# A change to a kernel

A Trainium2 kernel in raw Bass. Each change is traced through the code before it is run; then its result is given, and at the end why.

## The inputs

From the reference program:

~~~python
D_MODEL = 1024
BATCH = 1
SEQ = 1024
DEPTH = 1
GLA_HEADS = 4
GLA_DK = 64
GLA_DV = 128
GLA_RANK = 16
GLA_GATE_TEMP = 16.0
GLA_CHUNK = 64
GLA_WIDTH = GLA_HEADS * GLA_DV
DIFF_HEADS = 4
DIFF_DH = 64
DIFF_DV = 2 * DIFF_DH
DIFF_WIDTH = DIFF_HEADS * DIFF_DV
Q_BLOCK = 128
MIX_WIDTH = GLA_WIDTH + DIFF_WIDTH
REL_BUCKETS = 32
REL_MAX_DIST = 128
D_FF = 2816
CONV_WIDTH = 3
N_MOD = 6
EPS = 1e-6
IN_SIZES = (
    GLA_HEADS * GLA_DK,
    GLA_HEADS * GLA_DK,
    GLA_WIDTH,
    GLA_WIDTH,
    GLA_RANK,
    GLA_RANK,
    DIFF_HEADS * 2 * DIFF_DH,
    DIFF_HEADS * 2 * DIFF_DH,
    DIFF_WIDTH,
)
IN_TOTAL = sum(IN_SIZES)
_first_inputs = first_inputs
_narrow_inputs = first_inputs
DEPTH_2 = 2
GRID_W = 64
CTX_LEN = 256
MIX_WIDTH_2 = D_MODEL
S5_WIDTH = (3 * MIX_WIDTH_2) // 4
FNET_WIDTH = MIX_WIDTH_2 - S5_WIDTH
S5_H = 16
S5_GROUPS = S5_WIDTH // S5_H
S5_P = 64
FNET_GROUPS = 4
FNET_GW = FNET_WIDTH // FNET_GROUPS
POOL_WIDTH = MIX_WIDTH_2 // 2
CONV_K = 3
def setup_inputs(seed=0):
    out = dict(first_inputs(seed))
    for name, value in second_inputs(seed + 1).items():
        if name != "x":
            out[name + "_2"] = value
    return out
def setup_inputs(seed=0):
    import zlib
    import numpy as np
    out = dict(_drawn_inputs(seed))
    spreads = {}
    factors = {'diff_lambda_q1': 30.656,
     'diff_lambda_q2': 8.0,
     'ctx_2': 64.0,
     'c_ctx_2': 64.0,
     'norm_g_2': 8.0,
     'ada_b_2': 3.869,
     's5_lam_re_2': 64.0,
     's5_lam_im_2': 37.728,
     's5_log_step_2': 58.92,
     's5_b_re_2': 49.072,
     's5_b_im_2': 43.24,
     's5_c_re_2': 53.624,
     's5_c_im_2': 50.536,
     's5_d_2': 7.824,
     's5_glu_w_2': 2.905,
     's5_glu_b_2': 42.532,
     'pool_scale_2': 41.186,
     'final_g_2': 8.005}
    for name, (base, spread) in spreads.items():
        noise = np.random.default_rng([zlib.crc32(name.encode()), seed]).standard_normal(out[name].shape)
        drawn = base * np.exp(spread * noise) if base else spread * noise
        out[name] = __import__('jax').numpy.asarray(drawn.astype(out[name].dtype))
    for name, factor in factors.items():
        out[name] = (out[name] * factor).astype(out[name].dtype)
    return out
~~~

## The kernel

This version passes the check below. Parts that the changes do not touch are left out, as marked.

~~~python
import numpy as np
import concourse.bass as bass
from concourse import mybir
from contextlib import ExitStack
F32 = mybir.dt.float32
F32R = mybir.dt.float32r
ACT = mybir.ActivationFunctionType
ALU = mybir.AluOpType
P = 128
D = 1024
L = 1024
KD = D // P
# ... lines 13 to 27 left out
S5W = 768
K5 = S5W // P
GROUPS = 48
SH = 16
SP_ = 64
CT = 8
NC5 = LS // CT
NCTX = LC // CT
NLAT = L // CT
GB = 6
# ... lines 38 to 63 left out
def in_pairs(engine, n, body, after_first=lambda: None):
# ... lines 65 to 85 left out
        self.hi = [ctx.enter_context(nc.sbuf_tensor(f"w_hi{s}", [P, D], F32R)) for s in range(2)]
        self.lo = [ctx.enter_context(nc.sbuf_tensor(f"w_lo{s}", [P, D], F32R)) for s in range(2)]
        self.loaded = [ctx.enter_context(nc.semaphore(f"w_loaded{s}")) for s in range(2)]
# ... lines 89 to 98 left out
def project(nc, st, name, weights, n, kb, rhs_hi, rhs_lo, tokens, evacuator, evacuate, store=None, before=(), beside=None, stats=None,
            after=None, ahead=(), tail=None, late=False, early=0, vector_low=False, warm=0, open_gate=None):
# ... lines 101 to 116 left out
            def load(i):
                if i >= 2:
                    sp.wait_ge(st.split, base + i - 1)
                sp.dma_start(st.staged[i % 2][:, 0:widths[i]], units[i]).then_inc(st.loaded[i % 2], 16)
# ... lines 121 to 308 left out
    st.ready = len(ahead)
    st.late = late
    st.loads = [loads[0] + 16 * ((n + 1) // 2), loads[1] + 16 * (n // 2)]
# ... lines 312 to 318 left out
        self.nc, self.st, self.n, self.inputs, self.places = nc, st, n, inputs, places
# ... lines 320 to 410 left out
class PairInputs:
    KH = KD // 2
    def __init__(self, nc, g, ctx, name, norm, t1, t2, t3, hi, lo, strips_done):
        self.nc, self.norm, self.t1, self.t2, self.t3 = nc, norm, t1, t2, t3
        self.hi, self.lo, self.strips_done = hi, lo, strips_done
        self.t4 = (hi[:, 0:self.KH, BANK:L], lo[:, 0:self.KH, BANK:L])
        self.rise = ctx.enter_context(nc.sbuf_tensor(f"{name}_rise", [P, self.KH], F32))
        self.formed = ctx.enter_context(nc.semaphore(f"{name}_formed"))
        self.high_ready = ctx.enter_context(nc.semaphore(f"{name}_high"))
        self.low_ready = ctx.enter_context(nc.semaphore(f"{name}_low"))
    def products(self):
        hi, lo, half = self.hi, self.lo, self.KH
# ... lines 423 to 425 left out
        v, half, of = self.nc.vector, self.KH, self.norm.scaled_half
# ... lines 427 to 437 left out
        half, of = self.KH, self.norm.scaled_half
# ... lines 439 to 446 left out
        to = (self.t2, self.t1, self.t3, self.t4)[which]
        of = self.norm.scaled_half(0, self.KH) if which == 3 else to[2]
        self.nc.scalar.copy(to[0], of).then_inc(self.high_ready, 1)
    def low_of(self, dve, which):
        to, at = {2: (self.t2, 1), 3: (self.t3, 3), 1: (self.t1, 2), 4: (self.t4, 4)}[which]
# ... lines 452 to 455 left out
        of = self.norm.scaled_half(0, self.KH) if which == 4 else to[2]
# ... lines 457 to 460 left out
def odd_mixer(nc, g, st, x, rhs_hi, rhs_lo, y, work, before, inputs, ahead, open_gate, spilled):
    S = 4
# ... lines 463 to 466 left out
    n, N = len(ALONE), len(PAIRS)
# ... lines 468 to 476 left out
    taps = lambda k, j: g.vecs[:, VEC["conv_w2"] + 4 * k + j:VEC["conv_w2"] + 4 * k + j + 1]
    halves = (slice(0, BANK), slice(BANK, L))
    with ExitStack() as ctx:
# ... lines 480 to 482 left out
        loaded = ctx.enter_context(nc.semaphore("pool_loaded"))
# ... lines 484 to 511 left out
        def _(sp):
            def load(i):
                sp.dma_start(st.staged[i % 2][:, :], units[i]).then_inc(st.loaded[i % 2], 16)
# ... lines 515 to 802 left out
    st.ready = len(ahead)
    st.late = True
    st.taken += S
    st.loads = [loads[0] + 16 * (n // 2 + N), loads[1] + 16 * (n // 2 + N)]
class Store:
    def __init__(self, nc, ctx, name, tokens, to, back=None, left_open=None):
        self.places = [ctx.enter_context(nc.sbuf_tensor(f"{name}_place{s}", [P, tokens], F32)) for s in range(2)]
        self.stored = [(left_open or ctx).enter_context(nc.semaphore(f"{name}_stored{s}")) for s in range(2)]
        self.to, self.back, self.left_open = to, back, left_open is not None
class Norms:
    def __init__(self, nc, ctx):
# ... lines 814 to 864 left out
class InverseRms(Part):
    def __init__(self, nc, g, nm, ctx, name, x, kb, tokens, rstd=None, psum=None, squares=None, acc=None, cols=None, halved=False):
        self.nc, self.g, self.nm, self.x, self.kb = nc, g, nm, x, kb
        self.tiles = tokens // P
        self.sq = squares
        if squares is None:
            self.sq = [ctx.enter_context(nc.sbuf_tensor(f"sq_{name}{s}", [P, tokens], F32))[:, :] for s in range(2)]
        self.acc = acc
        if acc is None:
            self.acc = ctx.enter_context(nc.sbuf_tensor(f"acc_{name}", [P, tokens], F32))[:, :]
        self.rstd, self.in_sbuf, self.placed0 = rstd, rstd is not None, nm.n_placed
        nm.n_placed += self.in_sbuf
        if cols is None:
            cols = ctx.enter_context(nc.sbuf_tensor(f"rms_cols_{name}", [P, whole_lines(tokens // P)], F32))[:, 0:tokens // P]
        self.cols = cols
        if psum is None:
            psum = ctx.enter_context(nc.psum_tensor(f"ps_{name}", [P, -(-tokens // BANK) * BANK], F32))
# ... lines 882 to 908 left out
        nc, nm = self.nc, self.nm
# ... lines 910 to 964 left out
class HalvedRms:
    HALVES = (slice(0, BANK), slice(BANK, L))
    TILES = BANK // P
    def __init__(self, nc, g, nm, ctx, name, x, psum, squares, acc, residual_psum, evacuate):
        self.nc, self.g, self.nm, self.x, self.ps, self.sq, self.acc = nc, g, nm, x, psum, squares, acc
        self.last_ps, self.evacuate = residual_psum, evacuate
        self.cols = ctx.enter_context(nc.sbuf_tensor(f"rms_cols_{name}", [P, whole_lines(TT)], F32))[:, 0:TT]
        self.strips0, self.added0, self.n0 = nm.n_strips, nm.n_added, nm.n_halved
        nm.n_strips += KD - 1
        nm.n_added += KD - 1
        nm.n_halved += 1
# ... lines 976 to 983 left out
        nc, nm = self.nc, self.nm
# ... lines 985 to 1034 left out
class SplitHalves(Part):
    def __init__(self, nc, g, nm, st, ctx, name, x, weight, scale, shift, hi, lo, rms, t):
        self.nc, self.g, self.nm, self.st, self.x, self.t, self.rms = nc, g, nm, st, x, t, rms
        self.gain = ctx.enter_context(nc.sbuf_tensor(f"gain_{name}", [P, whole_lines(KD)], F32))[:, 0:KD]
        self.weight, self.scale, self.shift, self.hi, self.lo = weight, scale, shift, hi, lo
        self.split0, self.gain0, self.scaled0 = nm.n_split, nm.n_gains, nm.n_scaled
        nm.n_split += 2 * KD
        nm.n_gains += 1
        nm.n_scaled += 2 * KD
        self.strips, self.taken, self.loaded = st.strips, st.taken, st.loads[1]
# ... lines 1045 to 1066 left out
        nc, nm, st = self.nc, self.nm, self.st
# ... lines 1068 to 1086 left out
        st = self.st
# ... lines 1088 to 1099 left out
        st, nc = self.st, self.nc
# ... lines 1101 to 1121 left out
class SplitHalvesKept(SplitHalves):
    def __init__(self, nc, g, nm, st, ctx, name, x, weight, scale, shift, hi, lo, rms, kept):
        super().__init__(nc, g, nm, st, ctx, name, x, weight, scale, shift, hi, lo, rms, None)
        self.kept = kept.rearrange("p a (b t) -> p (a b) t", t=BANK)
# ... lines 1126 to 1131 left out
class ScaleSplit(Part):
    def __init__(self, nc, g, nm, ctx, name, x, kb, weight, scale, shift, hi, lo, rstd, t, halved=False):
        self.nc, self.g, self.nm, self.x, self.kb, self.t, self.rstd = nc, g, nm, x, kb, t, rstd
        self.gain = ctx.enter_context(nc.sbuf_tensor(f"gain_{name}", [P, whole_lines(kb)], F32))[:, 0:kb]
        self.weight, self.scale, self.shift, self.hi, self.lo = weight, scale, shift, hi, lo
        self.split0, self.gain0, self.scaled0 = nm.n_split, nm.n_gains, nm.n_scaled
        self.half0, self.halved = nm.n_half_split, halved
        self.half_scaled0 = nm.n_half_scaled
        nm.n_half_scaled += halved
        nm.n_half_split += halved
        nm.n_split += kb
        nm.n_gains += 1
        nm.n_scaled += kb
# ... lines 1145 to 1148 left out
        nc, nm, t = self.nc, self.nm, self.t
# ... lines 1150 to 1180 left out
class RunningRms(InverseRms):
    def __init__(self, nc, g, nm, ctx, name, x, kb, tokens, psum, squares, cols=None):
        super().__init__(nc, g, nm, ctx, name, x, kb, tokens, None, psum, squares, squares[0], cols)
        self.warm = True
        nm.n_strips, nm.n_added = self.strips0, self.added0
        self.squared = ctx.enter_context(nc.semaphore(f"squared_{name}"))
        self.counted = ctx.enter_context(nc.semaphore(f"counted_{name}"))
# ... lines 1188 to 1197 left out
class NormaliseSplit(Part):
    def __init__(self, nc, g, nm, ctx, name, x, kb, weight, scale, shift, hi, lo, rms, t, summed=False, inverted=False, also=None):
        self.nm, self.rms, self.summed, self.inverted, self.also = nm, rms, summed, inverted, also
        self.split = ScaleSplit(nc, g, nm, ctx, name, x, kb, weight, scale, shift, hi, lo, rms.rstd, t, rms.halved)
        self.kb, self.split0, self.half0 = kb, self.split.split0, self.split.half0
# ... lines 1203 to 1227 left out
class SplitParts(Part):
    def __init__(self, nc, nm, x, kb, hi, lo, halved=False, open_gate=None):
        self.open_gate = open_gate
        self.nc, self.nm, self.x, self.kb, self.hi, self.lo = nc, nm, x, kb, hi, lo
        self.split0, self.half0, self.halved = nm.n_split, nm.n_half_split, halved
        nm.n_half_split += halved
        nm.n_split += kb
# ... lines 1235 to 1261 left out
class OpenGate:
    def __init__(self, nc, st, ctx, name, k, ps, function, bias, out, other):
        self.nc, self.st, self.k, self.ps, self.function, self.bias, self.out, self.other = nc, st, k, ps, function, bias, out, other
        self.activated = ctx.enter_context(nc.semaphore(f"{name}_gate_activated"))
        self.multiplied = ctx.enter_context(nc.semaphore(f"{name}_gate_multiplied"))
        self.strips = None
# ... lines 1268 to 1275 left out
class OpenPair:
    def __init__(self, nc, ctx, name, k, z, out):
        self.nc, self.k, self.out, self.both = nc, k, out, z
        self.z = (z[:, 0, :], z[:, 1, :])
        self.activated = ctx.enter_context(nc.semaphore(f"{name}_gates_activated"))
        self.multiplied = ctx.enter_context(nc.semaphore(f"{name}_gates_multiplied"))
# ... lines 1282 to 1286 left out
class LoadStrips(Part):
    def __init__(self, x, dram, loaded, scalar_reads=False, behind=None):
        self.behind = behind
        self.x, self.dram, self.loaded, self.scalar_reads = x, dram, loaded, scalar_reads
# ... lines 1291 to 1330 left out
class S5Parameters:
# ... lines 1332 to 1336 left out
    def __init__(self, nc, g, f, ctx, par):
        def tile(name, cols, dt=F32):
            return ctx.enter_context(nc.sbuf_tensor(name, [P, cols], dt))[:, :]
# ... lines 1340 to 1346 left out
        self.loaded = ctx.enter_context(nc.semaphore("s5_par_in_loaded"))
# ... lines 1348 to 1364 left out
        for to, name in ((self.b_in, "s5_b"), (self.par[:, 2 * GROUPS * SH:4 * GROUPS * SH], "s5_c")):
# ... lines 1366 to 1494 left out
        to, x, y, op = (("bb_re", b_re, b_im, ALU.subtract), ("bb_im", b_im, b_re, ALU.add))[half]
# ... lines 1496 to 1501 left out
def front(nc, g, st, nm, lam, x_in, mixed, cond):
    PIECES = 4
    HALF = KD // 2 * BANK
    with ExitStack() as ctx:
# ... lines 1506 to 1516 left out
        row = [ctx.enter_context(nc.sbuf_tensor(f"ada_row{s}", [P, BANK], F32)) for s in range(PIECES)]
# ... lines 1518 to 1612 left out
def projections(nc, g, st, x_in, qk, fwd, mixed, kst_tok, decay, norm, hi, lo, cond, image_stored):
# ... lines 1614 to 1620 left out
    PIECES = 8
# ... lines 1622 to 1634 left out
    with ExitStack() as ctx:
# ... lines 1636 to 1649 left out
        stored = g.early("v_stored")
# ... lines 1651 to 1896 left out
    st.ready = 0
    st.loads = [loads[0] + 16 * ((n + 1) // 2), loads[1] + 16 * (n // 2)]
def gla_mixer(nc, g, mixed, kd, vtok, qk, fwd, kst_tok, decay, states):
# ... lines 1900 to 1903 left out
    with ExitStack() as ctx:
# ... lines 1905 to 1938 left out
        def gated_qk(d, s, h):
            row, by_dir = slice(DK * h, DK * h + DK), qk if d else fwd
# ... lines 1941 to 1944 left out
        def _(sp):
            def back(to, at, n, loaded):
# ... lines 1947 to 1980 left out
        def _(pe):
            def update(u):
# ... lines 1983 to 1985 left out
                for n in range(HALF * half, HALF * half + HALF):
                    tile, row, at = n // 2, CHUNK * (n % 2), (n // 2 % 4) * P
# ... lines 1988 to 2002 left out
            def outputs(n):
# ... lines 2004 to 2014 left out
                for d in range(2):
                    for c in range(2):
                        for h in range(2):
                            row, tok = slice(DK * h, DK * h + DK), t * P + c * CHUNK
# ... lines 2019 to 2107 left out
class BiasLine:
    def __init__(self, nc, g, ctx, onehot, line):
        self.nc, self.g, self.onehot, self.line = nc, g, onehot, line
        self.table = ctx.enter_context(nc.sbuf_tensor("rel_table", [BUCKETS, HEADS], F32))
        self.loaded = g.early("bias_loaded")
        self.looked_up = g.early("bias_looked_up")
        self.copied = g.early("bias_copied")
        self.stored = g.early("bias_line_stored")
    def load(self, act):
        act.dma_start(self.table[:, :], self.g.dram["rel_table"]).then_inc(self.loaded, 16)
        act.dma_start(self.onehot, self.g.dram["onehot"]).then_inc(self.loaded, 16)
# ... lines 2119 to 2134 left out
def diff_lambda(nc, g, lam, ctx):
# ... lines 2136 to 2138 left out
    loaded = g.early("lambda_loaded")
    by_dve = g.early("lambda_by_dve")
    by_act = g.early("lambda_by_act")
    def load(act):
        act.dma_start(rows[:, :, :].rearrange("p a d -> p (a d)"), g.dram["lambda"].to_broadcast([P, 4 * DK])).then_inc(loaded, 16)
# ... lines 2144 to 2158 left out
class Positions(Part):
    def __init__(self, nc, g, ctx, room):
        self.nc, self.g = nc, g
        self.row, self.part, self.step = room[:, 0, :].bitcast(mybir.dt.int32), room[:, 1, :].bitcast(mybir.dt.int32), room[:, 2:4, :]
        self.loaded = g.early("pos_loaded")
        self.by_dve = g.early("pos_by_dve")
# ... lines 2165 to 2185 left out
def general_bias(nc, g, image_stored):
# ... lines 2187 to 2189 left out
    with ExitStack() as ctx:
        def tile(name, shape, dt=F32):
            return ctx.enter_context(nc.sbuf_tensor(name, shape, dt))
# ... lines 2193 to 2198 left out
        loaded = g.early("general_loaded")
        prepared = g.early("general_prepared")
        by_dve = g.early("general_by_dve")
        stored = g.early("general_stored")
# ... lines 2203 to 2255 left out
def diff_attention(nc, g, st, mixed, kd, vtok, lam, image_stored):
    N = HEADS * TT
    base, loads = st.strips, tuple(st.loads)
    with ExitStack() as ctx:
        def tile(name, shape):
            return ctx.enter_context(nc.sbuf_tensor(name, shape, F32))
# ... lines 2262 to 2321 left out
        def _(pe):
            def scores(n):
                h = n // TT
                pe.wait_ge(q_ready, n + 1)
                for half in range(2):
                    if n:
                        pe.wait_ge(biased, 2 * n - 1 + half)
                    for i in range(2):
                        row, piece = slice(DK * i, DK * i + DK), half ^ (i * n % 2)
# ... lines 2331 to 2474 left out
    st.ready = 2
class ChunksBack:
    def __init__(self, nc, g, ctx, u, norm, spilled, most, last):
        self.nc, self.g, self.u, self.norm, self.spilled, self.most, self.last = nc, g, u, norm, spilled, most, last
    def load(self, sp, i):
        if i == 0:
            sp.wait_ge(self.spilled, 16)
            sp.wait_ge(self.norm.nm.scaled, self.norm.split.scaled0 + KD)
        n = P // SH
        rows = self.g.dram["u"][i * P:(i + 1) * P, :, :]
        for j in range(CT):
            sp.dma_start(self.u[j * SH:(j + 1) * SH, i * n:(i + 1) * n, :], rows[:, j, :].rearrange("(g h) c -> h g c", h=SH)).then_inc(self.most if i < K5 - 1 else self.last, 16)
# ... lines 2487 to 2493 left out
    def wait_last(self, pe):
        pe.wait_ge(self.last, 16 * CT)
class StepMatrices:
    N = GROUPS // MB
    OPS = 12
    def __init__(self, nc, g, ctx, room, par):
        def tile(name, shape):
            return ctx.enter_context(nc.sbuf_tensor(name, shape, F32))
        self.nc, self.g = nc, g
        self.of = par_views(par)
        self.bp = tile("s5_bp", [P, 2, MB, CT, SH])
        self.cp = room[:, 0:2 * MB * SLOTS * SH].rearrange("p (c i e h) -> p c i e h", c=2, i=MB, h=SH)
        self.bt, self.taps = tile("s5_bt", [P, 2, MB, P]), tile("s5_taps", [SH, MB, 2 * CT - 1, SH])
# ... lines 2507 to 2528 left out
    def store_lags(self, sp, b, lags):
        groups = slice((b % 2) * MB, (b % 2 + 1) * MB)
        for j in lags:
            sp.dma_start(self.g.dram["toeplitz"][b // 2, j * SH:(j + 1) * SH, groups, :],
                         self.taps[:, :, CT - 1 - j:2 * CT - 1 - j, :].rearrange("p i e h -> p i (e h)")).then_inc(self.taps_stored, 16)
    def all_stored(self, sp):
        sp.wait_ge(self.cp_stored, 16 * self.N)
        sp.wait_ge(self.bt_stored, 16 * self.N)
        sp.wait_ge(self.taps_stored, 16 * CT * self.N)
# ... lines 2538 to 2541 left out
    def product(self, pool, b, out, at, x, y, op, steps):
        v, (xa, ya), (xb, yb) = self.nc.gpsimd, x, y
# ... lines 2544 to 2548 left out
        v.tensor_tensor(out, wide(xa), stretched(ya), ALU.mult).then_inc(self.by_pool, 1)
# ... lines 2550 to 2580 left out
    def tap(self, pe, b, ps):
        for i in range(MB):
            for c, name in enumerate(("bb_re", "bb_im")):
                for d, a in ((0, 0), (1, SLOTS - CT)):
                    row = slice(SP_ * d, SP_ * d + SP_)
# ... lines 2586 to 2589 left out
    def take_taps(self, dve, b, ps):
# ... lines 2591 to 2593 left out
        if b:
            dve.wait_ge(self.taps_stored, 16 * CT * b)
# ... lines 2596 to 2600 left out
        v.tensor_tensor(here, kt[0][:, :, 0:SH], self.skip[:, b * MB:(b + 1) * MB, :], ALU.add).then_inc(self.taken, 1)
        dve.wait_ge(self.taken, 2 * b + 1)
        v.tensor_tensor(here, here, kt[1][:, :, P - SH:P], ALU.add).then_inc(self.taken, 1)
class SecondAda:
    FIRST = 12
    PIECES = 12
# ... lines 2607 to 2609 left out
    def __init__(self, nc, g, ctx, cond, w):
        self.nc, self.g, self.cond = nc, g, cond
        self.w = w
        self.acc = [ctx.enter_context(nc.sbuf_tensor(f"ada2_acc{s}", [P, 2, BANK], F32)) for s in range(2)]
        self.loaded = [ctx.enter_context(nc.semaphore(f"ada2_loaded{s}")) for s in range(2)]
        self.weighted = ctx.enter_context(nc.semaphore("ada2_weighted"))
        self.summed = ctx.enter_context(nc.semaphore("ada2_summed"))
        self.modulated = ctx.enter_context(nc.semaphore("ada2_modulated"))
# ... lines 2618 to 2623 left out
    def load(self, sp, q):
        if q >= 2:
            sp.wait_ge(self.weighted, self.ops(q - 1))
        sp.dma_start(self.w[q % 2], self.g.dram["w_ada"][self.FIRST + q // 4, :, (q % 4) * self.WIDE:(q % 4 + 1) * self.WIDE]
                     ).then_inc(self.loaded[q % 2], 16)
# ... lines 2629 to 2661 left out
class SplitAhead:
# ... lines 2663 to 2666 left out
    def __init__(self, nc, g, ctx, room, mats):
        self.nc, self.g, self.mats = nc, g, mats
        self.room, self.hi = room[0:2], [r.bitcast(F32R) for r in room[2:4]]
        self.loaded = [g.middle(f"fz_ahead_loaded{s}") for s in range(2)]
        self.high = g.middle("fz_ahead_high")
        self.low = g.middle("fz_ahead_low")
        self.stored = [g.middle(f"fz_ahead_stored{s}") for s in range(2)]
    def sync(self, sp, i):
        if i in self.STORE:
            q = self.STORE[i]
            sp.wait_ge(self.low, q + 1)
            sp.dma_start(self.g.dram["fz_lo"][q], self.room[q % 2]).then_inc(self.stored[q % 2], 16)
        for q in self.LOAD.get(i, ()):
# ... lines 2680 to 2682 left out
            if q >= 2:
                sp.wait_ge(self.stored[q % 2], 16 * (q // 2))
            sp.dma_start(self.room[q % 2], self.g.dram["w_fz"][q + 2]).then_inc(self.loaded[q % 2], 16)
# ... lines 2686 to 2694 left out
    def all_stored(self, engine):
        for s in range(2):
            engine.wait_ge(self.stored[s], 16 * (KD // 2))
def gated_ffn(nc, g, st, x, hi, lo, ps_dn, before, t_gate, t_val, a_hi, a_lo, mats, ada, ahead, ps_up, context, into, early):
# ... lines 2699 to 2714 left out
    with ExitStack() as ctx:
# ... lines 2716 to 2906 left out
        def _(dve):
# ... lines 2908 to 2924 left out
            def taps(j, which, t):
# ... lines 2926 to 2966 left out
    st.ready = len(ahead)
    st.loads = [loads[0] + 16 * (n // 2), loads[1] + 16 * (n // 2)]
class IntoBlockTwo:
    BY_POOL = KD // 2
    def __init__(self, nc, g, ctx, x, first, second, sq, spilled):
        self.nc, self.g, self.x, self.first, self.second, self.sq, self.spilled = nc, g, x, first, second, sq, spilled
        self.scaled = ctx.enter_context(nc.semaphore("x2_scaled"))
        self.by_pool = ctx.enter_context(nc.semaphore("x2_coded_by_pool"))
        self.by_dve = ctx.enter_context(nc.semaphore("x2_coded_by_dve"))
        self.row = sq[0][0:1, :]
        self.in_row = ctx.enter_context(nc.semaphore("x2_in_row"))
        self.row_by_act = ctx.enter_context(nc.semaphore("x2_row_by_act"))
        self.row_by_dve = ctx.enter_context(nc.semaphore("x2_row_by_dve"))
        self.squared = ctx.enter_context(nc.semaphore("x2_squared"))
# ... lines 2981 to 2991 left out
    def vector(self, dve):
# ... lines 2993 to 3002 left out
        self.nc.vector.tensor_copy(self.row[:, BANK:L], self.second.ps[0:1, BANK:L]).then_inc(self.row_by_dve, 1)
# ... lines 3004 to 3009 left out
    def squares(self, act):
# ... lines 3011 to 3014 left out
        self.nc.scalar.copy(self.row[:, 0:BANK], self.second.ps[0:1, 0:BANK]).then_inc(self.row_by_act, 1)
# ... lines 3016 to 3034 left out
class ContextNorm:
    SUMS, APPLY = KF - 3, KF - 2
    def __init__(self, nc, g, ctx, xc, room, weight, scale, shift):
        self.nc, self.g, self.xc, self.weight, self.scale, self.shift = nc, g, xc, weight, scale, shift
        self.sq = [r.rearrange("p c n -> p (c n)").rearrange("p (k t) -> p k t", t=LC) for r in room]
        self.cols = ctx.enter_context(nc.sbuf_tensor("context_cols", [P, LC // P], F32))
        self.gain = ctx.enter_context(nc.sbuf_tensor("context_gain", [P, KD], F32))
        self.loaded = ctx.enter_context(nc.semaphore("context_loaded"))
        self.squared = ctx.enter_context(nc.semaphore("context_squared"))
        self.added = ctx.enter_context(nc.semaphore("context_added"))
        self.summed = ctx.enter_context(nc.semaphore("context_summed"))
        self.inverted = ctx.enter_context(nc.semaphore("context_inverted"))
# ... lines 3047 to 3049 left out
    def load(self, sp):
        sp.dma_start(self.xc, self.g.dram["ctx"].rearrange("(k p) t -> p k t", p=P)).then_inc(self.loaded, 16)
# ... lines 3052 to 3069 left out
    def mean(self, dve, ps):
        dve.wait_ge(self.summed, 1)
        self.nc.vector.tensor_scalar(self.cols[:, :], ps[:, 0:LC // P], 1.0 / D, EPS, ALU.mult, ALU.add).then_inc(self.inverted, 1)
# ... lines 3073 to 3092 left out
class SplitContext(Part):
    def __init__(self, nc, ctx, xc, hi, lo):
        self.nc, self.xc, self.hi, self.lo = nc, xc, hi, lo
        self.high = ctx.enter_context(nc.semaphore("context_high"))
        self.low = ctx.enter_context(nc.semaphore("context_low"))
# ... lines 3098 to 3107 left out
    def wait(self, pe, i):
        pe.wait_ge(self.low, i + 1)
def bt_rooms(lo, hi):
    return [r[:, MB * k:MB * k + MB, 0:LC] for r in (lo, hi) for k in range(2)]
# ... lines 3112 to 3118 stand in the diff
    base, loads, taken = st.strips, tuple(st.loads), st.taken
    rhs_hi, rhs_lo = hi[:, :, LC:LS], lo[:, :, LC:LS]
    u_f, free_hi, free_lo = over_hi[:, :, 0:LC], over_hi[:, :, LC:LS], over_lo[:, :, LC:LS]
    low = over_lo[:, :, 0:LC]
    first_room, room = bt_rooms(lo[:, :, 0:LC].bitcast(F32), hi[:, :, 0:LC].bitcast(F32)), bt_rooms(over_lo, over_hi)
# ... lines 3124 to 3159 left out
    with ExitStack() as ctx:
        t1 = ctx.enter_context(nc.sbuf_tensor("s5_t1", [P, 2, GROUPS], F32))
        t2 = ctx.enter_context(nc.sbuf_tensor("s5_t2", [P, 2, GROUPS], F32))
# ... lines 3163 to 3178 left out
        by_act = ctx.enter_context(nc.semaphore("fnet_by_act"))
        folded = ctx.enter_context(nc.semaphore("fnet_folded"))
        y_stored = ctx.enter_context(nc.semaphore("fnet_stored"))
        loaded = [ctx.enter_context(nc.semaphore(f"s5_out_loaded{s}")) for s in range(ROOMS)]
# ... lines 3183 to 3189 stand in the diff
        FNET_IN = 2 + HT
        FNET_OUT = FNET_IN + 1
        block = ctx.enter_context(nc.Block())
        @block.sync
        def _(sp):
            def weights(i, s):
                sp.dma_start(st.staged[s][:, :], g.dram["w_fz"][i]).then_inc(st.loaded[s], 16)
            back.load_last(sp)
            for b in range(slots, UP):
                sp.wait_ge(updated, b - (slots - 1))
                load_bt(nc, g, sp, b, room[b % slots], bt_loaded[b % slots])
# ... lines 3201 to 3210 left out
            for i in range(2):
                sp.wait_ge(st.split, base + n - 1 + i)
                sp.dma_start(st.staged[i][:, 0:width], g.dram["w_glu"][i]).then_inc(st.loaded[i], 16)
# ... lines 3214 to 3216 left out
            for i in range(2 * S):
                row = slice(64 * (i % 2), 64 * (i % 2) + 64)
                sp.dma_start(fw[row, i // 2, 64 * (i % 2):64 * (i % 2) + 64], g.dram["fnet_w"][i]).then_inc(w_loaded, 16)
# ... lines 3220 to 3224 left out
            def load(b):
                s = b % ROOMS
                sp.dma_start(cp_room[s], g.dram["cp"][b].rearrange("p c i n -> p (c i n)").rearrange("p (r t) -> p r t", t=cp_room[s].shape[-1])
                             ).then_inc(loaded[s], 16)
                sp.dma_start(tap_room[s], g.dram["toeplitz"][b].rearrange("p i n -> p (i n)").rearrange("p (r t) -> p r t", t=tap_room[s].shape[-1])
                             ).then_inc(loaded[s], 16)
            load(0)
            load(1)
# ... lines 3233 to 3235 left out
            load(2)
            for b in range(ROOMS, N):
                sp.wait_ge(done, b - ROOMS + 1)
                load(b)
# ... lines 3240 to 3248 stand in the diff
                pool.wait_ge(st.hi_ready, base + i + 1)
                pool.wait_ge(low_loaded[i % 2], 16 * ((i - S) // 2) + 16)
                nc.gpsimd.memset(mark[:, i - S:i - S + 1], 0.0).then_inc(st.split, 1)
            pool.wait_ge(st.done, base + n)
            nc.gpsimd.memset(u_m[:, :, 0:1], 0.0)
            nc.gpsimd.memset(fw, 0.0).then_inc(cleared, 1)
            pool.wait_ge(gathered[1], 2)
# ... lines 3256 to 3260 left out
        def _(pe):
# ... lines 3262 to 3271 left out
            back.wait_most(pe)
            for b in range(UP):
                q, k = b % slots, b % 2
                if (b + 1) * MB > (K5 - 1) * (P // SH) >= b * MB:
                    back.wait_last(pe)
                pe.wait_ge(bt_loaded[q], 16 * (b // slots) + 16)
# ... lines 3278 to 3353 left out
        def _(act):
# ... lines 3355 to 3363 left out
            back.wait_stored(act)
# ... lines 3365 to 3388 left out
            def gelu(b, s, turn, first):
                act.wait_ge(done, b + 1)
                if not first:
                    act.wait_ge(stored[s], turn * 16)
# ... lines 3393 to 3399 stand in the diff
                nc.scalar.copy(states[s][lower, 0, :, :], of(lower, NCTX, b, 0)).then_inc(gathered[0], 1)
                if not (first and s == 0):
                    gelu(b - 1, 1 - s, turn - 1 + s, first)
                    put(b - 1, 1 - s)
            act.wait_ge(stepped, SCANNED)
            in_pairs(act, N, batch)
            gelu(N - 1, (N - 1) % 2, (N - 1) // 2, False)
            put(N - 1, (N - 1) % 2)
        @block.vector
        def _(dve):
            back.wait_stored(dve)
            nc.vector.memset(hist[:, 0, :, :], 0.0).then_inc(stepped, 1)
# ... lines 3412 to 3435 left out
            def gather(b):
# ... lines 3437 to 3442 left out
                last.then_inc(gathered[1], 1)
# ... lines 3444 to 3453 left out
                if 2 <= b < 2 + S:
                    fold(b - 2)
    st.strips += n
    st.ready = 2
# ... lines 3458 to 3465 stand in the diff
        nm.n_split += K5
    def in_order(self, k):
# ... lines 3468 to 3480 stand in the diff
    def low(self, k, c):
        return self.nc.vector.tensor_tensor(self.plain(self.lo, k)[:, c, :], self.in_order(k)[:, c, :],
                                            self.plain(self.hi, k)[:, c, :].bitcast(F32), ALU.subtract)
    def vector(self, dve):
        dve.wait_ge(self.nm.half_high, self.half0 + 1)
        self.low(0, slice(0, NLAT // 2)).then_inc(self.nm.half_split, 1)
        dve.wait_ge(self.nm.hi_ready, self.split0 + 1)
        self.low(0, slice(NLAT // 2, NLAT)).then_inc(self.nm.split, 1)
        for k in range(1, K5):
            dve.wait_ge(self.nm.hi_ready, self.split0 + k + 1)
            self.low(k, slice(0, NLAT)).then_inc(self.nm.split, 1)
def store_output(nc, g, st, x, rms):
    with ExitStack() as ctx:
        scaled = ctx.enter_context(nc.semaphore("out_scaled"))
        stored = ctx.enter_context(nc.semaphore("out_stored"))
# ... lines 3496 to 3524 left out
        def _(sp):
            for h in range(2):
                for k in range(KD):
                    sp.wait_ge(scaled, h * KD + k + 1)
                    sp.dma_start(g.dram["out"][k * P:(k + 1) * P, rms.HALVES[h]], x[:, k, rms.HALVES[h]]).then_inc(stored, 16)
            sp.wait_ge(stored, 2 * 16 * KD)
class Tiles:
    pass
def build(nc, dram, stop=None):
    g, f = Tiles(), Tiles()
    g.dram = dram
    whole = ExitStack()
    with whole:
        def tile(ctx, name, shape, dt=F32, side="left"):
            return ctx.enter_context(nc.sbuf_tensor(name, shape, dt, side=side))
        def semaphore(name):
            return whole.enter_context(nc.semaphore(name))
# ... lines 3542 to 3549 left out
        nm = Norms(nc, whole)
        x_loaded = [semaphore(f"x_loaded{i}") for i in range(2)]
        x_spilled, z_loaded, yf_loaded = semaphore("x_spilled"), semaphore("z_loaded"), semaphore("yf_loaded")
        u_most, u_last = semaphore("s5_u_loaded"), semaphore("s5_u_last_loaded")
        bt_loaded = [semaphore(f"s5_bt_loaded{s}") for s in range(4)]
# ... lines 3555 to 3587 left out
        st = Streams(nc, whole)
        st.g, st.nm = g, nm
# ... lines 3590 to 3638 left out
            a_hi, a_lo = ([tile(ctx, f"ff_{n}{s}", [P, L], F32R) for s in range(2)] for n in ("hi", "lo"))
# ... lines 3640 to 3662 left out
        with ExitStack() as ctx:
            parts = ctx.enter_context(ExitStack())
            hi, lo = tile(parts, "e_hi", [P, KD, LS], F32R), tile(parts, "e_lo", [P, KD, LS], F32R)
            with ExitStack() as inner:
                def chunked(i, s, ps):
                    return nc.vector.tensor_copy(to_u.places[s][:, :].rearrange("p (j c) -> p j c", j=CT),
                                                 ps.rearrange("p (c j) -> p j c", j=CT))
# ... lines 3670 to 3672 left out
                back = ChunksBack(nc, g, inner, u, latents, x_spilled, u_most, u_last)
                rooms = bt_rooms(lo[:, :, 0:LC].bitcast(F32), hi[:, :, 0:LC].bitcast(F32))
                def first_matrices(act):
                    for b, room in enumerate(rooms):
                        load_bt(nc, g, act, b, room, bt_loaded[b])
                to_u = Store(nc, inner, "u", LS, lambda i: g.dram["u"][bass.ds(i * P, P), :, :].rearrange("p j c -> p (j c)"),
                             back.load, left_open=ctx)
                back.stored = to_u.stored[(K5 - 1) % 2]
                project(nc, st, "u", g.dram["w_u"], K5, KD, hi, lo, LS, "vector", chunked, to_u,
                        before=(context, latents), ahead=[g.dram["w_fz"][i] for i in range(2)], tail=first_matrices, warm=7)
            entering.close()
# ... lines 3684 to 3702 stand in the diff
            def mix(dve, k):
                nc.vector.tensor_tensor(y[:, k, :], x[:, k, :], sig[:, k, :], ALU.mult)
            tabled = ctx.enter_context(nc.semaphore("sigmoid_table"))
            class SigmoidTable(Part):
                def scalar(self, act):
                    nc.scalar.activation(sig[:, 0, 0:1], g.ones[:, 0:1], ACT.Sigmoid).then_inc(tabled, 1)
            class GateInputs:
# ... lines 3710 to 3719 left out
                def vector(self, dve, i):
# ... lines 3721 to 3728 left out
                    nc.vector.tensor_tensor(by_step, by_step, ya[:, i, :].rearrange("p (t c) -> p c t", t=CT), ALU.mult).then_inc(gated, 1)
                    dve.wait_ge(gated, i + 1)
            room = open_gates.enter_context(nc.psum_tensor("ps_glu_last", [P, L], F32))
# ... lines 3732 to 3779 left out
def _strips(w):
    k, n = w.shape
    return np.ascontiguousarray(w.reshape(k // P, P, n // P, P).transpose(2, 1, 0, 3).reshape(n // P, P, k))
def _columns(a):
    return np.asarray(a).reshape(-1, P).T
# ... lines 3785 to 3790 left out
def _constants():
# ... lines 3792 to 3805 left out
    c["consts"] = np.concatenate([np.asarray(p, np.float32) for p in parts], axis=1)
    t = np.arange(L)
    turn = 2 * np.pi * ((t[:, None] * t[None, :]) % L) / L
    both = np.stack([np.cos(turn), -np.sin(turn)]) / np.sqrt(L * 64.0)
    c["dft"] = both.reshape(2, TT, P, L).transpose(1, 2, 0, 3).astype(np.float32)
    rel = np.arange(-(L - 1), L)
    onehot = np.zeros((BUCKETS, LINE), np.float32)
    onehot[_bucket(rel), np.arange(2 * L - 1)] = 1.0
    c["onehot"] = onehot
    order = list(range(BUCKETS // 2 - 1, -1, -1)) + list(range(BUCKETS // 2 + 1, BUCKETS))
    c["edges"] = np.array([[rel[_bucket(rel) == b].min() for b in order]], np.float32)
    inv = [1.0 / (np.minimum(t + w // 2, L) - np.maximum(t - w // 2, 0)) for w in POOL_WINDOWS]
    c["pool_inv"] = np.stack(inv).astype(np.float32)
    return c
# ... lines 3820 to 3833 stand in the diff
    pad = np.zeros((D, 16), w.dtype)
    lr = [w[:, 1536:1552], pad, w[:, 1552:1568], pad, pad, pad, pad, pad]
    d["w_in"] = _strips(np.concatenate([w[:, 0:512], w[:, 1024:1536], w[:, 1568:2592]] + lr, axis=1))
    d["w_v"] = _strips(np.concatenate([w[:, 512:1024], w[:, 2592:3104]], axis=1))
    d["dec_w"] = np.stack([a["gla_dec_w_fwd"][0], a["gla_dec_w_bwd"][0]])
    d["rel_table"], d["rel_row"] = a["rel_bias_table"], a["rel_bias_table"].reshape(1, -1)
    d["positions"] = a["positions"]
    d["pos_columns"] = a["positions"].reshape(TT, P)[:, ::-1].T
    d["lambda"] = np.concatenate([a[f"diff_lambda_{n}"][0] for n in ("q1", "k1", "q2", "k2")])[None, :]
    d["w_out"] = _strips(a["w_out"][0])
    up, down = _strips(a["w_up"][0]), a["w_down"][0].reshape(KF, P, D)
    units = [up[0], up[KF]]
    for j in range(1, KF):
# ... lines 3847 to 3853 stand in the diff
    b = lambda v: v[0].transpose(0, 2, 1, 3).reshape(P, GROUPS * SH)
    c = lambda v: v[0].transpose(0, 3, 1, 2).reshape(P, GROUPS * SH)
# ... lines 3856 to 3870 stand in the diff
    dram.update({n: nc.dram_tensor(f"scratch_{n}", shape, F32).ap() for n, shape in SCRATCH.items()})
    dram["out"] = nc.dram_tensor("out_x", (D, L), F32, kind="ExternalOutput").ap()
    build(nc, dram, stop)
def kernel(**inputs):
# ... lines 3875 to 3880 left out
    return np.ascontiguousarray(r.results[0]["out_x"].T)[None]
~~~

## The check

Each version is built for the chip and then run in the instruction-level simulator with its race detector on. The run must end, and the outputs must be finite and agree with the reference within bounds. A version can fail by a data race, a semaphore race, a deadlock, NaN or inf, wrong values, a read of memory that it has not written, or a refusal by the build. The simulator fills memory that was never written with NaN and refuses most reads of bytes that still belong to an earlier tile. The race detector takes semaphore waits and drains, with what follows from them, as order. Queue order serves between TensorE's matmuls and transposes, except in the row-tile case below; on another engine it does not order a compute instruction's write after an earlier compute instruction's read, whatever the distance. It also counts as data races, when nothing orders them, two engines on one PSUM bank and 32-partition quadrant, reads included; two matmuls from different row tiles of one tiling mode into one bank and quadrant; and two Pool instructions in which different Q7 cores both read or both write the same 16 partitions, the cores being counted from each operand's start partition. A wait on an engine's compute instruction covers its earlier compute instructions. Most reads of SBUF or PSUM bytes last written under another tensor's name are refused, padding included.

## Change 1, to the kernel above

~~~diff
--- before.py
+++ after.py
@@ -3112,7 +3112,7 @@
 def load_bt(nc, g, engine, b, room, loaded):
     return engine.dma_start(room, g.dram["bt"].rearrange("b k p n -> (b k) p n")[bass.ds(b, 1), :, :]
                             .rearrange("a p (r n) -> p (a r) n", n=LC)).then_inc(loaded, 16)
-def scan_and_outputs(nc, g, f, st, u, hist, hi, lo, over_hi, over_lo, back, bt_loaded):
+def scan_and_outputs(nc, g, f, st, u, hist, hi, lo, over_hi, over_lo, back, bt_loaded, stored, gelu_inputs):
     N, UP = GROUPS // GB, GROUPS // MB
     S = 2
     n = S + KD
@@ -3183,7 +3183,6 @@
         gathered = [ctx.enter_context(nc.semaphore(f"s5_gathered_{d}")) for d in ("fwd", "bwd")]
         done = ctx.enter_context(nc.semaphore("s5_out_done"))
         gelued = ctx.enter_context(nc.semaphore("s5_gelued"))
-        stored = [ctx.enter_context(nc.semaphore(f"s5_out_stored{s}")) for s in range(2)]
         lower, upper = slice(0, SP_), slice(SP_, P)
         STEPS = NC5 - 1
         SCANNED = 1 + 4 * STEPS
@@ -3240,9 +3239,10 @@
             for i in range(S):
                 sp.wait_ge(folded, 3 * (i + 1))
                 sp.dma_start(g.dram["yf"][i], yf[i]).then_inc(y_stored, 16)
-            for s in range(2):
-                sp.wait_ge(stored[s], 16 * (N // 2))
             sp.wait_ge(y_stored, 16 * S)
+            for x in gathered:
+                sp.wait_ge(x, N)
+            gelu_inputs.load_early(sp)
         @block.gpsimd
         def _(pool):
             for i in range(S, n):
@@ -3393,7 +3393,7 @@
                 nc.scalar.activation(y[s].rearrange("p i c -> p (i c)"), ps_b[:, s, 0:GB * NLAT], ACT.Gelu_apprx_tanh).then_inc(gelued, 1)
             def put(b, s):
                 act.wait_ge(gelued, b + 1)
-                act.dma_start(g.dram["y"][:, bass.ds(b * GB, GB), :], y[s]).then_inc(stored[s], 16)
+                act.dma_start(g.dram["y"][bass.ds(b * GB, GB), :, :].rearrange("g p c -> p g c"), y[s]).then_inc(stored[s], 16)
             def batch(b, s, turn, first):
                 if not first:
                     act.wait_ge(done, b - 1)
@@ -3458,8 +3458,8 @@
     st.taken += n
     st.loads = [loads[0] + 16 * (n // 2), loads[1] + 16 * (n // 2)]
 class LoadGelu(Part):
-    def __init__(self, nc, g, nm, ctx, ya, hi, lo):
-        self.nc, self.g, self.nm, self.ya, self.hi, self.lo = nc, g, nm, ya, hi, lo
+    def __init__(self, nc, g, nm, ctx, ya, stored):
+        self.nc, self.g, self.nm, self.ya, self.stored = nc, g, nm, ya, stored
         self.loaded = [ctx.enter_context(nc.semaphore(f"ya_loaded{k}")) for k in range(K5)]
         self.split0, self.half0, self.halved = nm.n_split, nm.n_half_split, True
         nm.n_half_split += 1
@@ -3468,13 +3468,22 @@
         return self.ya[:, bass.ds(k, 1), :].rearrange("p a (t c) -> p c (a t)", t=CT)
     def plain(self, x, k):
         return x[:, bass.ds(k, 1), :].rearrange("p a (c t) -> p c (a t)", t=CT)
+    def split_into(self, hi, lo):
+        self.hi, self.lo = hi, lo
+    def load(self, sp, b):
+        sp.wait_ge(self.stored[b % 2], 16 * (b // 2 + 1))
+        for g in range(b * GB, (b + 1) * GB):
+            k, row = divmod(g * SH, P)
+            sp.dma_start(self.ya[row:row + SH, k, :].rearrange("p (t c) -> p t c", t=CT),
+                         self.g.dram["y"][g].rearrange("(t h) c -> h t c", h=SH)).then_inc(self.loaded[k], 16)
+    def load_early(self, sp):
+        for b in range(GROUPS // GB - 1):
+            self.load(sp, b)
     def sync(self, sp):
-        chunks = self.g.dram["y"].rearrange("p g c -> (p g c)").rearrange("(t k p c) -> k p t c", t=CT, p=P, c=NLAT)
-        for k in range(K5):
-            sp.dma_start(self.ya[:, k, :].rearrange("p (t c) -> p t c", t=CT), chunks[k]).then_inc(self.loaded[k], 16)
+        self.load(sp, GROUPS // GB - 1)
     def scalar(self, act):
         for k in range(K5):
-            act.wait_ge(self.loaded[k], 16)
+            act.wait_ge(self.loaded[k], 16 * P // SH)
             for c, done in ((slice(0, NLAT // 2), self.nm.half_high), (slice(NLAT // 2, NLAT), self.nm.hi_ready)) if k == 0 else (
                     (slice(0, NLAT), self.nm.hi_ready),):
                 self.nc.scalar.copy(self.plain(self.hi, k)[:, c, :], self.in_order(k)[:, c, :]).then_inc(done, 1)
@@ -3684,19 +3693,22 @@
             hist = tile(scanning, "s5_hist", [P, NC5 + 1, 2, GROUPS], side="right")
             parts.close()
             over_hi, over_lo = tile(ctx, "over_hi", [P, KD, LS]), tile(ctx, "over_lo", [P, KD, LS])
-            scan_and_outputs(nc, g, f, st, u, hist, hi, lo, over_hi, over_lo, back, bt_loaded)
+            ya = nc.alloc_sbuf_tensor_at("ya", [P, K5, L], F32, offset=nc._sbuf_addr_for_side("left"))
+            y_stored = [semaphore(f"s5_out_stored{s}") for s in range(2)]
+            gelu = LoadGelu(nc, g, nm, whole, ya[:, :, :], y_stored)
+            scan_and_outputs(nc, g, f, st, u, hist, hi, lo, over_hi, over_lo, back, bt_loaded, y_stored, gelu)
         scanning.close()
         if stop == "s5":
             return
         y = tile(whole, "y_even", [P, KD, L], side="right")
         open_gates = whole.enter_context(ExitStack())
         with ExitStack() as ctx:
-            ya, sig = tile(ctx, "ya", [P, K5, L]), tile(ctx, "glu", [P, K5, L])
+            lo, sig = tile(ctx, "ya_lo", [P, K5, L], F32R), tile(ctx, "glu", [P, K5, L])
             yf = tile(ctx, "y_fnet", [P, KD - K5, L])
             loads = (LoadStrips(x[:, :, :], g.dram["z"].rearrange("k p t -> (k p) t"), z_loaded),
                      LoadStrips(yf[:, :, :], g.dram["yf"].rearrange("k p t -> (k p) t"), yf_loaded))
-            hi, lo = tile(ctx, "ya_hi", [P, K5, L], F32R), tile(ctx, "ya_lo", [P, K5, L], F32R)
-            gelu = LoadGelu(nc, g, nm, ctx, ya[:, :, :], hi, lo)
+            hi = tile(ctx, "ya_hi", [P, K5, L], F32R)
+            gelu.split_into(hi, lo)
             gated = ctx.enter_context(nc.semaphore("even_gated"))
             def gate(i, s, ps):
                 return nc.scalar.activation(sig[:, i, :], ps, ACT.Sigmoid, bias=g.vecs[:, i + VEC["glu_b"]:i + VEC["glu_b"] + 1])
@@ -3820,14 +3832,13 @@
 def _layout(i):
     a = {k: np.asarray(v) for k, v in i.items()}
     d = {}
-    by_place = np.arange(S5W).reshape(GROUPS, SH).T.reshape(-1)
     d["x"] = a["x"][0].T
     d["ctx"] = a["ctx_2"][0].T
     d["vecs"] = np.concatenate([_columns(v) for v in (
         a["c"], a["c_2"], a["c_ctx_2"], a["b_ada"], a["ada_b_2"], a["attn_norm_w"], a["gla_dec_b_fwd"], a["gla_dec_b_bwd"],
         a["gla_norm_w"], a["diff_norm_w"], a["ffn_norm_w"], a["conv_w"], a["conv_b"], a["final_norm_w"], a["norm_g_2"])]
         + [np.tile(a["s5_d_2"][0].T, (CT, 1))]
-        + [_columns(v) for v in (a["s5_glu_b_2"][:, by_place], a["pool_scale_2"], a["conv_w_2"], a["final_g_2"])], axis=1)
+        + [_columns(v) for v in (a["s5_glu_b_2"], a["pool_scale_2"], a["conv_w_2"], a["final_g_2"])], axis=1)
     w = np.concatenate([a["w_ada"][0], a["ada_w_2"][0], a["ada_w_2"][1]], axis=1)
     d["w_ada"] = w.reshape(KD, P, -1, BANK).transpose(2, 1, 0, 3).reshape(-1, P, KD * BANK)
     w = a["w_in"][0]
@@ -3847,7 +3858,7 @@
         units += [up[j], down[j - 1], up[KF + j]]
     d["w_ff"] = np.stack(units + [down[KF - 1]])
     w = a["even_w_in_2"][0]
-    d["w_u"], d["w_fz"] = _strips(w[:, 0:S5W]), _strips(np.concatenate([w[:, S5W:D], w[:, D:][:, by_place], w[:, D + S5W:]], axis=1))
+    d["w_u"], d["w_fz"] = _strips(w[:, 0:S5W]), _strips(np.concatenate([w[:, S5W:D], w[:, D:D + S5W], w[:, D + S5W:]], axis=1))
     state = lambda v: v[0].transpose(0, 2, 1).reshape(P, GROUPS)
     step = np.repeat(a["s5_log_step_2"][0], SP_, axis=0)
     d["s5_lam"] = np.concatenate([state(a["s5_lam_re_2"]), state(a["s5_lam_im_2"]), step], axis=1)
@@ -3856,15 +3867,15 @@
     d["s5_b"] = np.concatenate([b(a["s5_b_re_2"]), b(a["s5_b_im_2"])], axis=1)
     d["s5_c"] = np.concatenate([c(a["s5_c_re_2"]), c(a["s5_c_im_2"])], axis=1)
     d["fnet_w"] = a["fnet_w_2"][0]
-    d["w_glu"] = _strips(a["s5_glu_w_2"][0][by_place][:, by_place])
-    d["w_eo"] = _strips(np.concatenate([a["even_w_out_2"][0, by_place], a["even_w_out_2"][0, S5W:]]))
+    d["w_glu"] = _strips(a["s5_glu_w_2"][0])
+    d["w_eo"] = _strips(a["even_w_out_2"][0])
     w = a["odd_w_in_2"][0]
     d["w_opc"], d["w_ox"], d["w_ob"], d["w_oz"] = (_strips(w[:, m:n]) for m, n in ((0, D), (D, 1536), (1536, 2048), (2048, 3072)))
     d["pool_w"] = a["pool_w_2"][0]
     d["w_oo"] = _strips(a["odd_w_out_2"][0])
     return {k: np.ascontiguousarray(v) for k, v in d.items()}
 SCRATCH = {"line": (HEADS, LINE), "bias": (HEADS, L, L), "bt": (GROUPS // GB, GB // MB, P, 2 * MB * P), "cp": (GROUPS // GB, P, 2, GB, P),
-           "taps": (SH, GROUPS, (2 * CT - 1) * SH), "u": (S5W, CT, NC5), "y": (P, GROUPS, NLAT), "z": (KD, P, L),
+           "taps": (SH, GROUPS, (2 * CT - 1) * SH), "u": (S5W, CT, NC5), "y": (GROUPS, P, NLAT), "z": (KD, P, L),
            "yf": (KD - K5, P, L), "x2": (D, L)}
 def program(nc, arrays, stop=None):
     dram = {n: nc.dram_tensor(f"in_{n}", v.shape, mybir.dt.int32 if v.dtype == np.int32 else F32, kind="ExternalInput").ap() for n, v in arrays.items()}
~~~

### Trace

1. Hunks in order.
 - `scan_and_outputs` gains `stored` and `gelu_inputs`; the local `stored` pair goes.
 - The sync tail drops two waits on `stored`, and adds waits on both `gathered` semaphores and `load_early`.
 - `put` writes scratch `y` as (group, place, column).
 - `LoadGelu` takes `stored`, gains `split_into`, `load` and `load_early`, and waits for `16 * P // SH`.
 - `ya` moves to a fixed SBUF address above `over_lo`, and `lo` takes the old place of `ya`.
 - `_layout` drops `by_place` from the gate bias, `w_fz`, `w_glu` and `w_eo`. `SCRATCH["y"]` becomes (GROUPS, P, NLAT).

2. Are values still matched to weights? Before, flat y was (t h)(g)(c), read as `(t k p c)`, so place h*48+g held channel g*16+h. That is `by_place`. Now `divmod(g * SH, P)` gives g=0: k=0,row=0; g=7: k=0,row=112; g=8: k=1,row=0; g=47: k=5,row=112. `"(t h) c -> h t c"` puts y[g][16t+h, c] at `ya[row+h, k, 128t+c]`, channel 16g+h. The token order `(t c)` is as before. Bias, gate columns D to D+768, both sides of `w_glu`, and the first 768 rows of `w_eo` all become natural order. `w_u` and `s5_d` were never permuted. All four uses of `by_place` go, so the numbers agree.

3. Are the shapes legal? `put`: the DRAM side is [128, 6, 128] after `g p c -> p g c`, and `y[s]` is [128, 6, 128]. `load`: the destination is 16 partitions × 8 × 128 with partitions in dim 0, and the source is 16 × 8 × 128. Inner runs are 512 bytes and no later dim steps a partition, which is what the Trainium skill's DMA rules ask of an SBUF side. Inside `load`, the loop name `g` shadows nothing used, since `self.g.dram` is read.

4. Semaphore counts. N = 48/6 = 8. `load(b)` waits `16 * (b // 2 + 1)` on `stored[b % 2]`: b=0 gives 16, b=3 gives 32, b=6 gives 64 on slot 0, and b=7 gives 64 on slot 1. Each slot gets four puts, total 64. Could two puts of one slot be in flight together and fill each other's count? `gelu` for a slot waits `stored[s], turn * 16` before overwriting `y[s]`, and `put` waits for `gelued`, so puts of one slot are serial. For b=5, slot 1, turn 2, the wait is 32, which b=1 and b=3 supply. Each `loaded[k]` gets 8 DMAs of 16, so 128; `16 * P // SH` = 2048//16 = 128. Only the full sum is waited for. The DRAM read of y therefore follows its write.

5. Deadlock? `gathered[0]` is raised once per batch on ScalarE, and `gathered[1]` once per `gather` on VectorE; eight each matches `wait_ge(x, N)`. These waits come after all cp and tap loads on the sync queue, including the last `load(7)`, which needs `done` ≥ 5. Nothing later on that queue feeds the scan. Batch 7, gelu 6 and gelu 7 do not wait on `ya`, so this side ends.

6. The address of `ya`. `over_hi` and `over_lo` each take 8*1280*4 = 40,960 bytes, if LS = 1280 (`NC5`, `NLAT` and `LC` fit it). With base B, `ya` occupies B+81,920 to B+106,496. The scan's own `t1` and `t2` (384 bytes each) start on the same bytes, and the end may reach into `hist` on the right (161*2*48*4 = 61,824 bytes). Who still uses those when the DMAs write? `hist` is last read by the ScalarE gather and the VectorE gather, and both waits at N cover those reads. `t1` and `t2` serve the recurrence, which precedes VectorE's gathers and so lies under the `gathered[1]` wait. The `yf` stores are awaited before, at `y_stored`. Further tiles at 3163 to 3178 are left out.

7. The address of `ya` in the next scope. `lo` 24,576 + `sig` 24,576 + `yf` 8,192 + `hi` 24,576 = 81,920, so `hi` ends exactly where `ya` starts. The old scope also ended at B+106,496 beside the 32 KiB `y_even`, so `ya` clears that. Tiles opened later in that scope are in left-out lines. No printed write falls on `ya` before its reads.

8. Removed waits. Formerly both slots had to reach 64 in the scan's block. Now slot 0 reaches 64 through b=6, but slot 1 is awaited only to 48. The last put, b=7 from `y[1]`, may still be reading SBUF when the next block starts. What writes there? The sync queue waits 64 first inside `self.load(sp, 7)`. ScalarE is less bound: its copy to `hi` strip 0 needs only `loaded[0]`, whose eight groups (b=0 and 1) arrived early. VectorE then writes `lo` strip 0.

9. Which bytes are exposed? `lo` covers `over_hi` 0 to 24,576, and `hi` covers `over_lo` 16,384 to 40,960. Group 47 gates strip 5 of `hi` (over_lo 36,864 to 40,960) through `loaded[5]`. `sig` is written by the gate after matmuls over all six strips, and in one column by `SigmoidTable` after ScalarE's wait for `loaded[5]`, so it is ordered too. A `y[1]` under strip 5 of `hi` or under `sig` is safe; one under strips 0 to 4 of `hi` or `lo` would race. Its definition is in left-out lines, so this remains open.

10. Counters. `LoadGelu` now takes `nm.n_split` before the scan is built. The scan's visible instructions count on `st`, not `nm`, so `split0` stays. `split_into` sets `hi` and `lo` before `scalar` or `vector` is emitted. The eight semaphores now live to the end; the total cannot be formed here.

11. Weighing. Layout, counts and DRAM order close. The riskiest new access is the early DMA into `ya` over `hist`, closed by `sp.wait_ge(x, N)` on both gather semaphores. The remaining risk is the last put's source against the next block's early writes, which would be a data race if `y[1]` lies under early strips. No printed line shows a conflict, and the exact packing points to a planned placement. A pass is the likelier outcome, with a race as the alternative.

Verdict before the run: it passes the check (chance of passing: 62 in 100).

### Result

The version passed the check.

## Why change 1 passed

A near version failed with a data race:

~~~text
RaceCondition: Single-core race (core 0)
READ(scratch_y) without proper synchronization with prior op WRITE(scratch_y) that updates s5_out_stored0 to 48, but this READ only waited on s5_out_stored0 >= 32 since its last clear or decrement (8 increments before that are not counted). Both are SDMA packets (numbered per (queue, engine) ring, over the whole run, in the order their producers registered them): prior is packets on HWDGE queue of Activation (qActDynamicHW) engines 0,1,2,3,4,5,6,7,8,9,10,11,12,13,14,15 (#12 on engine 0); current is packets on HWDGE queue of SP (qSPDynamicHW) engines 0,1,2,3,4,5,6,7,8,9,10,11,12,13,14,15 (#571  [cut]
[cut]
~~~

From that version to this one (the hunks that bear on the fault; 4 others are left out):

~~~diff
--- before.py
+++ after.py
@@ -3394,5 +3394,5 @@
             def put(b, s):
                 act.wait_ge(gelued, b + 1)
-                act.dma_start(g.dram["y"][:, bass.ds(b * GB, GB), :], y[s]).then_inc(stored[s], 16)
+                act.dma_start(g.dram["y"][bass.ds(b * GB, GB), :, :].rearrange("g p c -> p g c"), y[s]).then_inc(stored[s], 16)
             def batch(b, s, turn, first):
                 if not first:
@@ -3471,18 +3471,18 @@
     def split_into(self, hi, lo):
         self.hi, self.lo = hi, lo
-    def load(self, sp, k):
-        last = (P * (k + 1) - 1) // (GB * SH)
-        for b in (last - 1, last):
-            sp.wait_ge(self.stored[b % 2], 16 * (b // 2 + 1))
-        chunks = self.g.dram["y"].rearrange("p g c -> (p g c)").rearrange("(t k p c) -> k p t c", t=CT, p=P, c=NLAT)
-        sp.dma_start(self.ya[:, k, :].rearrange("p (t c) -> p t c", t=CT), chunks[k]).then_inc(self.loaded[k], 16)
+    def load(self, sp, b):
+        sp.wait_ge(self.stored[b % 2], 16 * (b // 2 + 1))
+        for g in range(b * GB, (b + 1) * GB):
+            k, row = divmod(g * SH, P)
+            sp.dma_start(self.ya[row:row + SH, k, :].rearrange("p (t c) -> p t c", t=CT),
+                         self.g.dram["y"][g].rearrange("(t h) c -> h t c", h=SH)).then_inc(self.loaded[k], 16)
     def load_early(self, sp):
-        for k in range(K5 - 1):
-            self.load(sp, k)
+        for b in range(GROUPS // GB - 1):
+            self.load(sp, b)
     def sync(self, sp):
-        self.load(sp, K5 - 1)
+        self.load(sp, GROUPS // GB - 1)
     def scalar(self, act):
         for k in range(K5):
-            act.wait_ge(self.loaded[k], 16)
+            act.wait_ge(self.loaded[k], 16 * P // SH)
             for c, done in ((slice(0, NLAT // 2), self.nm.half_high), (slice(NLAT // 2, NLAT), self.nm.hi_ready)) if k == 0 else (
                     (slice(0, NLAT), self.nm.hi_ready),):
@@ -3877,5 +3876,5 @@
     return {k: np.ascontiguousarray(v) for k, v in d.items()}
 SCRATCH = {"line": (HEADS, LINE), "bias": (HEADS, L, L), "bt": (GROUPS // GB, GB // MB, P, 2 * MB * P), "cp": (GROUPS // GB, P, 2, GB, P),
-           "taps": (SH, GROUPS, (2 * CT - 1) * SH), "u": (S5W, CT, NC5), "y": (P, GROUPS, NLAT), "z": (KD, P, L),
+           "taps": (SH, GROUPS, (2 * CT - 1) * SH), "u": (S5W, CT, NC5), "y": (GROUPS, P, NLAT), "z": (KD, P, L),
            "yf": (KD - K5, P, L), "x2": (D, L)}
 def program(nc, arrays, stop=None):
~~~

The easiest place to break is the DRAM read of `y`, which now starts before all batches are stored. In `load`, `sp.wait_ge(self.stored[b % 2], 16 * (b // 2 + 1))` precedes six DMAs that read only `self.g.dram["y"][g]` for batch b's own groups, the rows that `put(b, s)` wrote. Batch 4 waits for `stored[0]` at 48, batch 6 for 64, and the last batch for `stored[1]` at 64. The rule from the skill page is that a DMA reading another's output must wait for its full completion count.

The near version kept `y` as (P, GROUPS, NLAT) and read `"(t k p c) -> k p t c"`. There place h*48+g runs over all 48 groups, so every strip needs every batch. It waited only for `last - 1` and `last`: batches 0 and 1 for k=0, 1 and 2 for k=1, 2 and 3 for k=2. The message shows a read covered to `s5_out_stored0 >= 32` against the write that raises it to 48, batch 4's put. The read is likely one of strips 0 to 2: the wait on `gathered` brings even strip 0 to 32, because ScalarE had waited for 32 before `gelu(4)`. In the starting kernel the sync engine waited for both slots at 64 before any such read.

On a chip. No chip run of this version is shown, and a pass in the simulator leaves that open.

The trace in hindsight. Step 4 decided it, with steps 2 and 3 showing that each batch's read covers only its own groups. The counts hold on recount: 64 per slot, 128 per `loaded[k]`, 81,920 bytes below `ya`. Step 6 rested partly on left-out lines for the uses of `t1`, `t2` and `hist`, and steps 7 and 9 on tiles that are not printed, the place of `y[1]` among them. The pass settles for the checker that the last put's source meets no unordered write in the next block, and that nothing still uses the bytes under `ya`. Whether placement or an order between blocks protects `y[1]` stays unshown.

To carry over. When a wait for all stores is replaced by a wait per batch, work out from the scratch layout which batches each load really reads, and check that the semaphore value awaited covers every one of them.
